# A change to a kernel

A Trainium2 kernel in raw Bass. Each change is traced through the code before it is run; then its result is given, and at the end why.

## The inputs

From the reference program:

~~~python
D_MODEL = 1024
BATCH = 1
SEQ = 256
DEPTH = 2
CHUNK = 64
EPS = 1e-6
ROPE_BASE = 10000.0
RET_HEADS = 4
RET_DIM = 128
RET_VDIM = 128
ATT_HEADS = 8
ATT_DIM = 64
ATT_LEFT_CHUNKS = 8
REL_CLIP = 128
REL_SIZE = CHUNK - 1 + REL_CLIP + 1
SB_HEADS = 16
SB_DIM = 64
SB_BLOCK = 128
N_EXPERTS = 16
N_GROUPS = 4
TOP_K = 2
D_EXPERT = 512
N_EVEN = (DEPTH + 1) // 2
N_ODD = DEPTH // 2
RET_W = RET_HEADS * RET_DIM
RET_VW = RET_HEADS * RET_VDIM
ATT_W = ATT_HEADS * ATT_DIM
EVEN_IN = 2 * RET_W + 2 * RET_VW + 3 * ATT_W
EVEN_MIX = RET_VW + ATT_W
EVEN_SPLITS = (RET_W, 2 * RET_W, 2 * RET_W + RET_VW, 2 * RET_W + 2 * RET_VW,
               2 * RET_W + 2 * RET_VW + ATT_W, 2 * RET_W + 2 * RET_VW + 2 * ATT_W)
SB_W = SB_HEADS * SB_DIM
ODD_IN = 3 * SB_W
HEAD_DIM = 64
N_A_LAYERS = DEPTH // 2
N_B_LAYERS = DEPTH - N_A_LAYERS
MEM_LEN = 256
MEM_HEADS = 4
MEM_W = MEM_HEADS * HEAD_DIM
RWKV_HEADS = (D_MODEL - MEM_W) // HEAD_DIM
RWKV_W = RWKV_HEADS * HEAD_DIM
BLOCK = 128
def setup_inputs(seed=0):
    out = dict(first_inputs(seed))
    for name, value in second_inputs(seed + 1).items():
        if name != "x":
            out[name + "_2"] = value
    return out
def setup_inputs(seed=0):
    import zlib
    import numpy as np
    out = dict(_drawn_inputs(seed))
    spreads = {}
    factors = {'att_q_norm_g': 8.0,
     'att_k_norm_g': 3.64,
     'ffn_pre_norm_2': 4.765,
     'mix_norm_2': 3.517,
     'ffn_post_norm_2': 5.769,
     'mem_norm_2': 8.0,
     'mem_q_norm_2': 8.0,
     'mem_k_norm_2': 8.0,
     'a_w_up_2': 5.368,
     'a_a0_2': 3.176,
     'a_kk_scale_2': 64.0,
     'a_k_a_2': 6.016,
     'a_lnx_g_2': 52.633,
     'a_lnx_b_2': 64.0,
     'b_q_norm_2': 8.0,
     'kv_norm_2': 22.355,
     'kv_k_norm_2': 21.697,
     'rel_bias_2': 17.36}
    for name, (base, spread) in spreads.items():
        noise = np.random.default_rng([zlib.crc32(name.encode()), seed]).standard_normal(out[name].shape)
        drawn = base * np.exp(spread * noise) if base else spread * noise
        out[name] = __import__('jax').numpy.asarray(drawn.astype(out[name].dtype))
    for name, factor in factors.items():
        out[name] = (out[name] * factor).astype(out[name].dtype)
    return out
~~~

## The kernel

This version passes the check below. Parts that the changes do not touch are left out, as marked.

~~~python
from contextlib import ExitStack
import math
import numpy as np
import concourse.bass as bass
from concourse import mybir
F32 = mybir.dt.float32
F32R = mybir.dt.float32r
BF16 = mybir.dt.bfloat16
U32 = mybir.dt.uint32
I32 = mybir.dt.int32
ALU = mybir.AluOpType
ACT = mybir.ActivationFunctionType
AX = mybir.AxisListType
P = 128
T = 256
NT = T // P
# ... lines 17 to 23 left out
CHUNK = 64
# ... lines 25 to 55 left out
ADA_ENDS = [sum(KD * len(js) for js in ADA_ROWS[:s + 1]) for s in range(len(ADA_ROWS))]
# ... lines 57 to 110 left out
class Plan:
# ... lines 112 to 122 left out
    def add(self, kind, what, free, slot=None, parts=1):
# ... lines 124 to 136 left out
    def gemm(self, name, width, deep=KD, feat=(), between=()):
        g = dict(base=self.gemm_chunks, n=-(-width // 512), width=width, pieces=[], parts=[], split=self.split, deep=deep)
        between = list(between)
        for c in range(g["n"]):
# ... lines 141 to 143 left out
            parts = [(lo, cols, k0, ks) for lo in range(0, w, cols) for k0 in range(0, deep, ks)]
# ... lines 145 to 158 left out
    def swiglu(self, name, n):
        first = len(self.pieces)
# ... lines 161 to 219 left out
PL = plan()
STAGES = {**PL.gemms, **PL.swi}
NORMS = ["n_mem", "n_even", "n_moe0", "n_odd", "n_moe1", "n_pre0", "n_mix0", "n_post0", "n_kv", "n_mix1", "n_post1"]
SHIFTED = ["n_even", "n_moe0", "n_odd", "n_moe1"]
# ... lines 224 to 229 left out
HT, XN, PROJ, ROWS, WORK = 0, 2048, 4096, 11264, 15360
# ... lines 231 to 236 left out
NORM_OF = {"n_moe0": "even_out", "n_odd": "moe0", "n_moe1": "odd_out", "n_pre0": "moe1", "n_mix0": "pre0",
           "n_post0": "a_out", "n_kv": "post0", "n_mix1": "pre1", "n_post1": "b_out"}
STREAMED = list(NORM_OF)
def squares(nm):
    if nm not in STREAMED:
        return [(t, 0, D, 0, None) for t in range(NT)]
    src = NORM_OF[nm]
# ... lines 244 to 259 left out
def build(nc, a, out):
    ctx = ExitStack()
    with ctx:
        def sb(name, shape, dt=F32):
            return ctx.enter_context(nc.sbuf_tensor(name, shape, dt))
        sems = {}
        def sem(name):
            if name not in sems:
                sems[name] = ctx.enter_context(nc.semaphore(name))
            return sems[name]
        scratch_bias = nc.dram_tensor("bias_rows", [20, 512], F32, kind="Internal").ap()
# ... lines 271 to 280 left out
        keep = sb("keep", [P, a["c_keep"].shape[1]])
# ... lines 282 to 286 left out
        cact = sb("cact", [P, KD])
        tiny = sb("tiny", [P, 184])
        gains64 = sb("gains64", [P, 8, 64])
        router_w = sb("router_w", [P, KD, NE])
        router_b = sb("router_b", [P, NE])
        order_i = sb("order_i", [P, 4], I32)
# ... lines 293 to 298 stand in the diff
            if len(dims) == 2:
                return v.rearrange("p (a b) -> p a b", a=dims[0])
            if len(dims) == 3:
                return v.rearrange("p (a b c) -> p a b c", a=dims[0], b=dims[1])
            return v
        off = 0
        K = {}
# ... lines 306 to 312 left out
        acc_0 = [view(PROJ, PIECE), view(ROWS, PIECE), view(ROWS + PIECE, PIECE)]
        grow = [[view(ROWS + 2048 * l + 1024 * j, D) for j in range(2)] for l in range(2)]
        def piece(n):
            s = PL.pieces[n]["slot"]
            return ring[:, s * PIECE:(s + 1) * PIECE] if s < RAW else view(PROJ + PIECE * (s - RAW), PIECE)
        rwkv_par = ring[:, 0:2 * PIECE]
        def bc(ap, shape):
            return ap.to_broadcast(shape)
# ... lines 321 to 333 left out
        memx = view(PROJ + 2048, NT, D)
        mem_h = [view(PROJ + 4096, KD, T), view(WORK + 5376, KD, T)]
# ... lines 336 to 358 left out
        for nm, first, last in (("n_pre0", 4, 3), ("n_post0", 4, None), ("n_post1", 4, None), ("n_odd", None, 3), ("n_mix0", None, 3),
                                ("n_mix1", None, 3)):
            src_ = NORM_OF[nm]
            if first is None:
                first = 2 * (PL.gemms[{"n_odd": "odd_in", "n_mix0": "a_in", "n_mix1": "b_q"}[nm]]["base"] % 4)
# ... lines 364 to 410 left out
        slots_a, slots_b = view(HT, KD, T), view(PROJ + ADA_W, KD, P)
# ... lines 412 to 425 left out
        q_mem_a = view(PROJ + 5120, NT, 256)
        F = view(PROJ, SHIFT_TILES, T)
        sh_tmp = [view(PROJ + 5632 + 260 * i, 260) for i in range(4)]
        W = [view(WORK + 1536 * i, 6, T) for i in range(6)]
        Wf = [view(WORK + 1536 * i, 1536) for i in range(6)]
        Fr, Fk, Fv = F[:, 0:6, :], F[:, 6:12, :], F[:, 12:18, :]
# ... lines 432 to 434 left out
        q_mem_t = view(PROJ + 5632, 2, T)
        mem_p = [view(XN, 2, T), view(XN + 1280, 2, T)]
        mem_pt = [view(PROJ + 6144 + 512 * i, 512) for i in range(2)]
        e_up, e_down = view(ROWS, 1536), view(ROWS + 1536, 6, T)
        key_norm = W[5][0:12, 0, :]
        head_spread = view(ROWS, 768)[0:12]
        v_tok, b_tok, k_tok = (view(WORK + 1536 * i, NT, 768) for i in range(3))
        TT = pool[:, ROWS:ROWS + 1536].rearrange("p (i m n) -> p i m n", i=6, m=4)
# ... lines 443 to 455 stand in the diff
        state = pool[:, WORK + 7680:WORK + 8832].rearrange("p (c i n) -> p c i n", c=3, i=6)
        y_r = xn[:, :, 0:768]
        yc = view(WORK + 4608, NT, 768)
        y_add = rwkv_par[:, 0:1536].rearrange("p (t n) -> p t n", t=NT)
        kd_t = view(PROJ, 6, T)
        v_d = view(PROJ + 1536, NT, 768)
        kd = view(WORK, NT, 768)
        q_d = view(PROJ + 3072, NT, D)
        qd_t = view(PROJ + 5120, 8, T)
# ... lines 465 to 467 left out
        def job(kind, h, t):
            half = slice(64 * (h % 2), 64 * (h % 2) + 64)
            halves = [slice(64 * e, 64 * e + 64) for e in range(2)]
            qs, n = slice(P * t, P * t + P), P * (t + 1)
# ... lines 472 to 551 left out
        def _(sp):
# ... lines 553 to 562 left out
            def load(n, src, k):
                s = PL.pieces[n]["slot"]
                sp.dma_start(piece(n).rearrange("p (k n) -> p k n", k=k), src).then_inc(sem(f"landed{s}"), 16)
            def static_piece(n):
# ... lines 567 to 571 left out
                if kind == "ada":
                    src = a["ada_w"][0].rearrange("(p t) n -> p (t n)", t=KD)
                    load(n, src[:, what * PIECE:(what + 1) * PIECE].unsqueeze(1), 1)
                elif kind == "gemm":
                    name, o, cols, k0, ks = what
                    src = {"even_in": a["even_w_in"][0], "even_out": a["even_w_out"][0], "odd_in": a["odd_w_in"][0],
# ... lines 578 to 580 left out
                elif kind == "rwkv":
                    for m, (o, src) in enumerate((
# ... lines 583 to 586 left out
                        sp.dma_start(rows[:, o:o + src.shape[1]], src).then_inc(sem("rwkv_in"), 16)
# ... lines 588 to 590 left out
            def moe(name):
# ... lines 592 to 594 left out
                for n in range(m["first"], m["first"] + 6 * NE):
# ... lines 596 to 602 left out
                    if kind in ("pgate", "pup", "pdown"):
                        w = a[{"pgate": "exp_w_gate", "pup": "exp_w_up", "pdown": "exp_w_down"}[kind]]
                        dst = piece(n).rearrange("p (k e n) -> p k e n", k=2, e=2)
                        for e in range(2):
                            src = w[layer, 4 * group[3] + 2 * c + e]
                            if kind == "pdown":
                                src = src[P * half:P * half + P, :].rearrange("p (h n) -> p h n", h=2)
                            else:
                                src = src.rearrange("(k p) n -> p k n", p=P)[:, 2 * half:2 * half + 2, :]
                            sp.dma_start(dst[:, :, e, :], src).then_inc(sem(f"landed{pc['slot']}"), 16)
# ... lines 613 to 632 left out
        def _(pl):
            pl.dma_start(cact[:, :], a["c"].rearrange("a (p t) -> p (a t)", t=KD)).then_inc(sem("c_in"), 16)
            def mem_weights(layer, half):
                src = a["mem_w_kv_2"][layer].rearrange("(k p) n -> p k n", p=P)[:, 4 * half:4 * half + 4, :]
                pl.dma_start(mem_w[layer][half], src).then_inc(sem("mem_w1" if layer else f"mem_w0{half}"), 16)
# ... lines 638 to 666 left out
            def toeplitz(dst, row, t):
                n = P * (t + 1)
                src = bass.AP(tensor=scratch_bias.tensor, offset=row * 512 + 128 - P * t, ap=[[1, P], [1, n]])
# ... lines 670 to 709 left out
            for n in range(ADA_ENDS[1], ADA_ENDS[2], 2):
                first = (n - ADA_ENDS[1]) // 2
                if first == 0:
                    pl.wait_ge(sem("mod_cols"), 3)
                elif first == 1:
                    pl.wait_ge(sem("norm_xn"), 2 * NORMS.index("n_odd") + 2)
                elif first == 2:
# ... lines 717 to 724 left out
            for n in range(ADA_ENDS[2], ADA_ENDS[3]):
                if n > ADA_ENDS[2] + 1:
                    pl.wait_ge(sem("ada1_used"), n - 1)
                ada_load(n)
            pl.wait_ge(sem("x_new"), 4)
            pl.wait_ge(sem("mem_out"), 64)
# ... lines 731 to 736 stand in the diff
            pl.wait_ge(sem("w_used"), PL.done_at[PL.gemms["b_q"]["base"]])
            for g in range(3):
                for h in range(4):
                    for t in range(NT):
                        toeplitz(bias_dil(g, h, t), 8 + 4 * g + h, t).then_inc(sem("bias_in"), 16)
# ... lines 742 to 744 left out
        def flat(v):
            return v if len(v.shape) == 2 else v.rearrange("p a b -> p (a b)")
        def blocks_tok(src, tiles, dst):
            s = [src(j, t) for j in range(tiles) for t in range(NT)]
            return [(s[4 * b:4 * b + 4], dst(2 * b, min(2, tiles - 2 * b))) for b in range(-(-tiles // 2))]
        def blocks_feat(srcv, dst):
            s = [srcv[:, i, P * t:P * t + P] for t in range(NT) for i in range(6)]
            return [(s[4 * b:4 * b + 4], dst[:, 512 * b:512 * b + 512]) for b in range(3)]
        def into(v):
            return lambda j, n: flat(v[:, j:j + n, :])
        TRS = {
# ... lines 756 to 760 left out
            "rw_v": blocks_feat(Fv, flat(v_tok)),
            "rw_kk": [([W[3][:, i, P * t:P * t + P] for t in range(NT) for i in (2 * b, 2 * b + 1)],
                       kk_tok[:, :, T * b:T * b + T]) for b in range(3)],
            "rw_b": blocks_feat(W[5], flat(b_tok)),
            "rw_k": blocks_feat(Fk, flat(k_tok)),
# ... lines 766 to 781 left out
        def _(pe):
            def transposes(nm, *ready):
                for r in ready:
                    pe.wait_ge(sem(r[0]), r[1])
                for i, (srcs, _) in enumerate(TRS[nm]):
                    B = TR_BASE[nm] + i
# ... lines 788 to 836 left out
            def gemm(nm, beside=None):
# ... lines 838 to 846 left out
                for c in range(g["n"]):
# ... lines 848 to 854 left out
                    for lo, cols, k0, ks in g["parts"][c]:
# ... lines 856 to 858 left out
                        if kind in ("feat", "shift"):
                            for f in range(2):
                                fs, dst = slice(P * f, P * f + P), bank(pair + lo // 256)[:, T * f:T * f + T]
# ... lines 862 to 867 left out
                        else:
                            for t in range(NT):
                                ts, dst = slice(P * t, P * t + P), bank(pair + t)[:, lo:lo + cols]
# ... lines 871 to 1135 left out
            def moe(nm):
# ... lines 1137 to 1313 left out
                def expert_down(e):
# ... lines 1315 to 1317 left out
                    for half in range(2):
# ... lines 1319 to 1321 left out
                        for f in range(2):
                            hh, hl = (z[:, e % 2].rearrange("p a b -> p (a b)")[:, P * (2 * half + f):P * (2 * half + f) + P]
                                      for z in (hid_hi, hid_lo))
                            for h in range(2):
                                o, hs = bank(6 + h), slice(512 * h, 512 * h + 512)
                                first, last = e % 4 == 0 and half == 0 and f == 0, e % 4 == 3 and half == 1 and f == 1
# ... lines 1328 to 1384 left out
            for s in range(2, 11):
# ... lines 1386 to 1396 left out
                if s >= 3:
# ... lines 1398 to 1403 left out
                    if 1 <= p <= 6:
                        turn_, first = (p - 1) // 2, KD * (p % 2)
# ... lines 1406 to 1474 left out
            for t in range(NT):
                for i in range(6):
                    m = pe.matmul(bank(0)[:, 12 * t + 2 * i:12 * t + 2 * i + 2], W[4][:, i, P * t:P * t + P],
                                  rk_cols[:, i, :], start=True, stop=True)
            m.then_inc(sem("rw_bonus_ps"), 1)
# ... lines 1480 to 1483 left out
            halves = [slice(64 * e, 64 * e + 64) for e in range(2)]
            eye = par[:, 3584:3648]
            four_eye = eye.unsqueeze(1).to_broadcast([P, 4, CHUNK])
            def chunk_products(g, banks, left, right, swapped=False):
                for s in range(2):
                    for t in range(NT):
                        for q in range(2):
                            tk, o = slice(P * t + 64 * q, P * t + 64 * q + 64), P * s + 64 * t
                            for e in range(2):
                                m = pe.matmul(bank(banks[e])[halves[1 - q if swapped else q], o:o + 64], left[halves[e], 2 * g + s, tk],
                                              right[halves[e], 2 * g + s, tk], start=True, stop=True)
                                m_last[e] = m
            m_last = [None, None]
            def first_level(g):
                for s in range(2):
                    pe.matmul(bank(2 + 2 * s)[:, 0:T], ident, four_eye, start=True, stop=False, skip_group_check=True)
                chunk_products(g, (0, 1), W[3], W[5])
# ... lines 1501 to 1507 stand in the diff
            first_level(0)
            for g in range(3):
                for l in range(6):
                    for s in range(2):
                        i = 2 * g + s
# ... lines 1513 to 1515 left out
                        if l == 0:
                            for q in range(2):
                                pe.matmul(bank(2 + 2 * s)[halves[1 - q], 0:T], eye[halves[q]], flat(t_x[s])[halves[q]], start=False,
# ... lines 1519 to 1524 left out
                        for m4 in range(4):
                            cols = slice(64 * m4, 64 * m4 + 64)
                            if 0 < l < 5:
                                for q in range(2):
                                    m = pe.matmul(bank(2 + 2 * s)[halves[1 - q], cols], TT[halves[q], i, m4, :],
                                                  t_x[s][halves[q], m4, :], start=False, stop=l == 4, skip_group_check=True)
                                    if m4 == 3:
                                        m.then_inc(sem("rw_t_ps"), 1)
                            for q in range(2):
                                m = pe.matmul(bank(3 + 2 * s)[halves[q], cols], t_x[s][halves[q], m4, :],
                                              TT[halves[q], i, m4, :] if l else eye[halves[q]], start=False, stop=l == 5,
                                              skip_group_check=True)
                                if m4 == 3:
# ... lines 1538 to 1569 stand in the diff
                    if l == 5 and g < 2:
                        first_level(g + 1)
            pe.wait_ge(sem("rw_tt0"), 18)
            pe.wait_ge(sem("rw_tt1"), 18)
            pe.wait_ge(sem("rw_u"), 6)
            y_ps, begun = bank(0, 3), set()
            def first(b, half):
# ... lines 1577 to 1579 left out
            for i in range(7):
                if i < 6:
                    if i > 0:
                        pe.wait_ge(sem("rw_bk"), i)
                    for w, left in enumerate((W[5], Fk)):
                        for t in range(NT):
                            for q in range(2):
                                tk, o = slice(P * t + 64 * q, P * t + 64 * q + 64), P * w + 64 * t
                                for e in range(2):
                                    m = pe.matmul(bank(4 + e)[halves[q], o:o + 64], left[halves[e], i, tk],
                                                  Fr[halves[e], i, tk], start=True, stop=True)
                                    m_last[e] = m
                    for m in m_last:
# ... lines 1593 to 1595 left out
                    for m4 in range(4):
                        t, o = m4 % 2, 128 * i + 64 * (m4 // 2)
                        for w, right in enumerate((kk_tok, U)):
                            for hq in halves:
                                m = pe.matmul(bank(3)[hq, P * m4 + 64 * w:P * m4 + 64 * w + 64], TT[hq, i, m4, :],
                                              right[hq, t, o:o + 64], start=True, stop=True)
                                m_last[hq.start // 64] = m
                    for m in m_last:
# ... lines 1604 to 1667 left out
            m_last[0].then_inc(sem("pe_rows"), 1)
# ... lines 1669 to 1671 left out
            m_last[0].then_inc(sem("rw_y_ps"), 1)
# ... lines 1673 to 1717 left out
        def _(act):
# ... lines 1719 to 1729 left out
            def mem_moved(l):
# ... lines 1731 to 1733 left out
                act.activation(mem_keys_tok[:, l], ps[:, :, 0:256], ACT.Copy).then_inc(sem("mem_moved"), 1)
# ... lines 1735 to 1798 left out
            def gemm(nm, last=None, first=None, after=None):
# ... lines 1800 to 1803 left out
                for c in range(g["n"]):
                    G = g["base"] + c
                    kind, dst = gemm_dst(nm, c)
# ... lines 1807 to 1828 left out
                    if kind == "copy":
                        d = dst[:, 0, :]
                        act.activation(d, ps[:, 0:d.shape[1]], ACT.Copy).then_inc(sem("ev_act"), 1)
# ... lines 1832 to 1838 left out
                    elif kind == "shift":
                        for f in range(4):
# ... lines 1841 to 1844 left out
                            act.activation(tmp[:, 1:T + 1], bank(2 * (G % 4) + f // 2)[:, T * (f % 2):T * (f % 2) + T],
                                           ACT.Copy, scale=rcols[:, n:n + 1]).then_inc(sem("shift_mu"), 1)
                    if 2 * c + 4 < count:
                        split_piece(nm, 2 * c + 4, 2 * c + 4)
            def transposes(nm):
                for i, (srcs, dst) in enumerate(TRS[nm]):
                    B = TR_BASE[nm] + i
                    if B % 2 == 0:
                        act.wait_ge(sem("tr_done"), B + 1)
                        src = bank(4 + B % 4)[:, 0:P * len(srcs)]
                        act.activation(dst, src if len(dst.shape) == 2 else src.rearrange("p (t n) -> p t n", t=NT),
                                       ACT.Copy).then_inc(sem("tr_act"), 1)
            def even_turned(nm, some):
                for i in some:
                    B = TR_BASE[nm] + i
# ... lines 1860 to 1862 left out
            def heads_squares(n, parts):
                for dst, v in zip(SQUARED[n], parts):
                    act.activation(dst, v, ACT.Square).then_inc(sem("heads_sq"), 1)
# ... lines 1866 to 1876 left out
            def mix_split(nm, blocks):
                for i in blocks:
                    b, at = MIX[nm][i]
                    act.wait_ge(sem("mix_ps"), MIX_BASE[nm] + i + 1)
                    act.activation(flat(h_hi[:, 2 * b:2 * b + 2, :]), bank(at), ACT.Copy).then_inc(sem("h_split_hi"), 1)
            def swiglu(nm, beside=None):
# ... lines 1883 to 1887 left out
                def low(kind, c, out_):
                    b = 4 if kind == "gate" else 6
                    act.wait_ge(sem("w_used"), U0 + FFN_AT[kind, c] + 1)
                    act.activation(out_, psum[:, b:b + 2, T:2 * T], ACT.Copy).then_inc(sem("low_moved"), 1)
# ... lines 1892 to 1904 left out
            def attention(kind, beside=None):
                jobs, base = JOBS[kind], JOB_BASE[kind]
                probs, probs_t = probs_of(kind)
                for j in range(len(jobs) + 1):
                    J = base + j
                    if j < len(jobs):
# ... lines 1911 to 1915 left out
                        src, segs = logits(j, groups), len(groups[0])
                        dst = probs[j % 2]
# ... lines 1918 to 1934 left out
            def row_moved(n, b):
                act.wait_ge(sem("mod_rows"), n)
                act.activation(grow[1][n - 3], bank(b, 2), ACT.Copy).then_inc(sem("mod_rows_in"), 1)
# ... lines 1938 to 1944 left out
            def even_first(c):
# ... lines 1946 to 1952 left out
                if c == 6:
                    for i in range(2):
                        act.wait_ge(sem("ret_pv"), i + 1)
                        act.activation(xn[:, :, T * i:T * i + T].rearrange("p t (h n) -> p h t n", n=P),
                                       bank(4 + i).rearrange("p (h t n) -> p h t n", h=2, t=NT), ACT.Copy).then_inc(sem("ret_moved"), 1)
# ... lines 1958 to 1968 left out
            def beside_att(j):
                if j == 0:
                    act.wait_ge(sem("mod_rows"), 1)
                    act.activation(grow[0][0], bank(6, 2), ACT.Copy).then_inc(sem("mod_rows_in"), 1)
# ... lines 1973 to 1985 left out
            def router(layer):
                act.wait_ge(sem("router_ps"), layer + 1)
                act.activation(rt_sc, bank(4)[:, 0:2 * NE], ACT.Sigmoid).then_inc(sem("router_sig"), 1)
                if layer == 0:
                    act.wait_ge(sem("mod_rows"), 2)
                    act.activation(grow[0][1], bank(0, 2), ACT.Copy).then_inc(sem("mod_rows_in"), 1)
                act.wait_ge(sem("comb_ps"), 2 * layer + 1)
                act.activation(flat(comb_b[:, 0:2, :]), bank(6), ACT.Copy).then_inc(sem("side_act"), 1)
            def moe(nm, norm_nm):
# ... lines 1995 to 2010 left out
                def pair_turned(q):
                    act.wait_ge(sem("pair_hid"), 9 * layer + 4 * q + 3)
                    act.activation(pair_hid_t[q], bank(6), ACT.Copy).then_inc(sem("pair_hid"), 1)
                def pair_out():
                    act.wait_ge(sem("pair_used"), 24 * layer + 24)
                    act.activation(pair_y, bank(6, 2), ACT.Copy).then_inc(sem("pair_hid"), 1)
                for n in range(3):
                    split(n)
                for c in range(WIDE):
# ... lines 2020 to 2025 left out
                    if c == 0:
                        split(3)
                        act.wait_ge(sem("sel_T_ps"), 2 * layer + 1)
                        act.activation(flat(sel_t[:, 0:2, :]), bank(6), ACT.Copy).then_inc(sem("side_act"), 1)
# ... lines 2030 to 2055 left out
                def turned(e):
                    act.wait_ge(sem("hid_turned"), SPARSE * layer + e + 1)
                    act.activation(flat(hid_hi[:, e % 2]), bank(2), ACT.Copy).then_inc(sem("hid_round"), 1)
# ... lines 2059 to 2095 left out
            for s in range(2, 11):
                if s < 8:
                    soft(s)
                if 2 <= s <= 9:
# ... lines 2100 to 2103 left out
                    act.activation(sb_a[p % 3], psum[:, 2 * (p % 3):2 * (p % 3) + 2, 0:384], ACT.Exp).then_inc(sem("sb_exp"), 1)
                if s >= 3:
                    p = s - 3
                    act.wait_ge(sem("sb_pv"), 2 * p + 2)
                    act.activation(h_hi[:, p, :], bank(6 + p % 2)[:, 0:T], ACT.Copy).then_inc(sem("h_split_hi"), 1)
# ... lines 2109 to 2123 left out
            def low_parts():
# ... lines 2125 to 2127 left out
                for i in range(6):
                    m = act.activation(W[4][:, i, :], Fk[:, i, :], ACT.Square, scale=rcols[:, 32 + i:33 + i])
# ... lines 2130 to 2132 left out
            for i in range(6):
                m = act.activation(W[0][:, i, :], bank(i // 2)[:, T * (i % 2):T * (i % 2) + T], ACT.Sigmoid,
                                   bias=rcols[:, 20 + i:21 + i])
            m.then_inc(sem("rw_sig"), 1)
            for i in range(6):
                m = act.activation(W[1][:, i, :], bank(3 + i // 2)[:, T * (i % 2):T * (i % 2) + T], ACT.Sigmoid,
# ... lines 2139 to 2144 left out
            for n in range(3):
                m = act.activation(flat(gate)[:, 512 * n:512 * n + 512], bank((7, 0, 1)[n]), ACT.Copy)
# ... lines 2147 to 2149 left out
            for i in range(6):
                m = act.activation(W[4][:, i, :], W[1][:, i, :], ACT.Identity, scale=rcols[:, 38 + i:39 + i],
# ... lines 2152 to 2158 left out
                elif j == 2:
                    act.activation(e_up, Wf[2], ACT.Exp, scale=DECAY).then_inc(sem("rw_dec"), 1)
                elif j == 3:
                    act.activation(flat(e_down), Wf[2], ACT.Exp, scale=-DECAY).then_inc(sem("rw_dec"), 1)
            attention("mem0", decays)
            for nm in ("rw_v", "rw_kk", "rw_b", "rw_k"):
# ... lines 2165 to 2174 stand in the diff
                    for s in range(2):
                        i = 2 * g + s
                        if l < 5:
                            act.wait_ge(sem("rw_t_ps"), 20 * g + 4 * l + 2 * s + 2)
                            act.activation(flat(t_t[s]), bank(2 + 2 * s)[:, 0:T], ACT.Copy).then_inc(sem("rw_t"), 1)
                        if s == 1:
                            act.wait_ge(sem("rw_tt_ps"), 24 * g + 4 * l + 4)
                            act.activation(flat(TT[:, i]), bank(5)[:, 0:T], ACT.Copy).then_inc(sem("rw_tt1"), 1)
                    if l == 3:
                        for s in range(2):
                            i = 2 * g + s
                            act.wait_ge(sem("rw_u_ps"), 2 * i + 2)
                            act.activation(U[:, :, P * i:P * i + P].rearrange("p t (e n) -> p t e n", e=2),
                                           bank(6 + s)[:, 0:T].rearrange("p (e t n) -> p t e n", e=2, t=NT), ACT.Copy)\
# ... lines 2189 to 2191 left out
            for i in range(7):
                if i < 6:
                    act.wait_ge(sem("rw_gh_ps"), 2 * i + 2)
                    src = bank(3).rearrange("p (e t w n) -> p w t e n", e=2, t=NT, w=2)
                    for w, dst in enumerate((neg_g[i % 2], neg_h[i % 2])):
                        m = act.activation(dst.rearrange("p t (e n) -> p t e n", e=2), src[:, w], ACT.Copy, scale=-1.0)
                    m.then_inc(sem("rw_gh"), 1)
                if i >= 1:
# ... lines 2200 to 2202 left out
                    cols = slice(64 * j, 64 * j + 64)
                    act.activation(turn[:, :, 0:3:2, cols], bank(6)[:, 0:T].rearrange("p (w c n) -> p w c n", w=2, c=2),
                                   ACT.Copy)
                    act.activation(turn[:, :, 1, cols], bank(7)[:, 0:T].rearrange("p (w n) -> p w n", w=2)[:, :, 0:64],
                                   ACT.Copy).then_inc(sem("rw_b"), 1)
# ... lines 2208 to 2210 left out
            act.activation(y_r[:, 0, :], bank(0, 3)[:, 0:768], ACT.Copy).then_inc(sem("rw_y"), 1)
# ... lines 2212 to 2251 left out
        def _(dve):
# ... lines 2253 to 2277 left out
            def norm(nm):
# ... lines 2279 to 2300 left out
                for k in range(KD):
                    gain = NGAIN[nm][:, k:k + 1]
                    dve.wait_ge(sem("norm_T"), 8 * n + k + 1)
                    if nm in SHIFTED:
                        m4 = 4 * SHIFTED.index(nm) + k // 2 + 1
# ... lines 2306 to 2309 left out
                        dve.wait_ge(sem("norm_act" if k % 2 else "norm_dve"), m4)
# ... lines 2311 to 2316 left out
            def gemm(nm, then=None, first=None, beside=None):
# ... lines 2318 to 2321 left out
                for c in range(g["n"]):
# ... lines 2323 to 2325 left out
                    kind, dst = gemm_dst(nm, c)
# ... lines 2327 to 2340 left out
                    if kind == "copy":
                        d = dst[:, 1, :]
                        dve.tensor_copy(d, ps[:, 0:d.shape[1]]).then_inc(sem("ev_dve"), 1)
# ... lines 2344 to 2382 left out
            def transposes(nm):
                for i, (srcs, dst) in enumerate(TRS[nm]):
                    B = TR_BASE[nm] + i
                    if B % 2 == 1:
                        dve.wait_ge(sem("tr_done"), B + 1)
                        src = bank(4 + B % 4)[:, 0:P * len(srcs)]
# ... lines 2389 to 2427 left out
            def attention(kind, beside=None):
                jobs, base = JOBS[kind], JOB_BASE[kind]
                for j in range(len(jobs) + 2):
# ... lines 2431 to 2438 left out
                    if j >= 2:
# ... lines 2440 to 2444 left out
                        dve.tensor_tensor(o.rearrange("p (g d) -> p g d", g=n),
                                          bank(6 + j % 2)[:, 0:64 * n].rearrange("p (g d) -> p g d", g=n),
                                          bc(erec[:, j % 2, 0:n].unsqueeze(2), [P, n, 64]), ALU.mult).then_inc(sem("att_o"), 1)
# ... lines 2448 to 2463 left out
            def swiglu(nm, then=None, beside=None):
# ... lines 2465 to 2470 left out
                def gate_sum(c):
                    dve.wait_ge(sem("low_moved"), 2 * (L0 + c) + 1)
                    h = hid[c % 2]
                    dve.tensor_tensor(h, h, psum[:, 4:6, 0:T], ALU.add).then_inc(sem("hid_part"), 1)
# ... lines 2475 to 2513 left out
            def mod_cols(layer, halves, n):
                dve.wait_ge(sem("mod_cols"), n)
                ps = bank((0, 2, 3)[n - 1])
                for j in halves:
                    cols = ps[:, 0 if layer else 2 * KD * j:2 * KD if layer else 2 * KD * j + 2 * KD]
                    dst = mcols[:, layer, 2 * j:2 * j + 2].rearrange("p j k -> p (j k)")
# ... lines 2520 to 2950 left out
            def prepare(j):
# ... lines 2952 to 2954 left out
                elif j == 1:
                    dve.wait_ge(sem("rw_sig"), 3)
                    step(dve.tensor_tensor(flat(Fk), flat(Fk), Wf[4], ALU.mult))
                elif j == 2:
                    dve.tensor_tensor(Wf[4], flat(Fr), flat(Fk), ALU.mult).then_inc(sem("rw_prepared"), 1)
# ... lines 2960 to 2967 left out
            for i in range(6):
                m = dve.scalar_tensor_tensor(
                    out=W[3][:, i, :], in0=Fk[:, i, :], scalar=rcols[:, 32 + i:33 + i],
# ... lines 2971 to 2976 left out
            dve.tensor_tensor(flat(Fk), flat(Fk), e_up, ALU.mult).then_inc(sem("rw_scaled"), 1)
# ... lines 2978 to 2981 left out
            for c in range(4):
                m = dve.tensor_copy(pend[:, :, c:c + 1], e_down[:, :, 64 * c + 63:64 * c + 64])
            dve.wait_ge(sem("rw_bonus_ps"), 1)
            dve.tensor_copy(bonus, bank(0)[:, 0:24]).then_inc(sem("rw_scaled"), 1)
            transposes("rw_k")
            levels = par[:, 3072:3456].rearrange("p (l n) -> p l n", l=6)
# ... lines 2988 to 2997 stand in the diff
                        if l == 0:
                            dve.wait_ge(sem("rw_x_ps"), 22 * g + 2)
                            src = psum[:, 0:2, P * s:P * s + P].rearrange("p e (t n) -> p e t n", t=NT)
                            dst, mask = t_x[s].rearrange("p (e t) n -> p e t n", e=2), over(levels[:, 0, :], 2, NT)
                        else:
                            dve.wait_ge(sem("rw_x_ps"), 22 * g + 4 * l + 2 * s)
                            src, dst, mask = tiles(bank(s)[:, 0:T]), t_x[s], over(levels[:, l, :], 4)
                        dve.tensor_tensor(dst, src, mask, ALU.mult).then_inc(sem("rw_x"), 1)
# ... lines 3006 to 3016 stand in the diff
                    dve.wait_ge(sem("rw_bk_ps"), 2 * i + 2)
                    dve.tensor_tensor(out_m[i % 2].rearrange("p e w t n -> p e (w t) n"),
                                      psum[:, 4:6, 0:T].rearrange("p e (m n) -> p e m n", m=4), over(inc, 2, 4), ALU.mult)\
                       .then_inc(sem("rw_bk"), 1)
                if i >= 1:
                    dve.wait_ge(sem("rw_turn_ps"), 2 * i)
                    r_t = Fr[:, i - 1, :].rearrange("p (t q n) -> p q t n", t=NT, q=2)
                    dve.tensor_tensor(r_t, r_t, psum[:, 6:8, 256:384].rearrange("p q (t n) -> p q t n", t=NT), ALU.add)\
                       .then_inc(sem("rw_r"), 1)
                if i < 2:
                    by_head = y_add[:, i, :].rearrange("p (h d) -> p h d", h=12)
                    step(dve.tensor_tensor(by_head, v_tok[:, i, :].rearrange("p (h d) -> p h d", h=12),
                                           bc(hss[:, 12 * i:12 * i + 12].unsqueeze(2), [P, 12, 64]), ALU.add))
                    step(dve.tensor_tensor(by_head, by_head, bc(bonus[:, 12 * i:12 * i + 12].unsqueeze(2), [P, 12, 64]), ALU.mult))
# ... lines 3031 to 3040 left out
            for c in range(3):
                if c > 0:
                    dve.wait_ge(sem("rw_s_ps"), 2 * c)
                src = bank(3 + c)[:, 0:384] if c else turn[:, 1, 0, :]
                dve.tensor_tensor(state[:, c], src.rearrange("p (i n) -> p i n", i=6),
                                  bc(pend[:, :, c:c + 1], [P, 6, 64]), ALU.mult).then_inc(sem("rw_state"), 1)
            for t in range(NT):
                cols, out_t = slice(12 * t, 12 * t + 12), yc[:, t, :]
# ... lines 3049 to 3055 left out
                step(dve.tensor_tensor(by_head, by_head, bc(hrstd[:, cols].unsqueeze(2), [P, 12, 64]), ALU.mult))
# ... lines 3057 to 3123 left out
~~~

## The check

Each version is built for the chip and then run in the instruction-level simulator with its race detector on. The run must end, and the outputs must be finite and agree with the reference within bounds. A version can fail by a data race, a semaphore race, a deadlock, NaN or inf, wrong values, a read of memory that it has not written, or a refusal by the build. The simulator fills memory that was never written with NaN and refuses most reads of bytes that still belong to an earlier tile. The race detector takes semaphore waits and drains, with what follows from them, as order. Queue order serves between TensorE's matmuls and transposes, except in the row-tile case below; on another engine it does not order a compute instruction's write after an earlier compute instruction's read, whatever the distance. It also counts as data races, when nothing orders them, two engines on one PSUM bank and 32-partition quadrant, reads included; two matmuls from different row tiles of one tiling mode into one bank and quadrant; and two Pool instructions in which different Q7 cores both read or both write the same 16 partitions, the cores being counted from each operand's start partition. A wait on an engine's compute instruction covers its earlier compute instructions. Most reads of SBUF or PSUM bytes last written under another tensor's name are refused, padding included.

## Change 1, to the kernel above

~~~diff
--- before.py
+++ after.py
@@ -293,6 +293,9 @@
         psum = ctx.enter_context(nc.psum_tensor("psum", [P, 8, 512], F32))
         def bank(b, n=1):
             return psum[:, b, :] if n == 1 else psum[:, b:b + n, :].rearrange("p b n -> p (b n)")
+        def both(first, second):
+            return bass.AP(tensor=first.tensor, offset=first.offset,
+                           ap=[first.ap[0], [second.offset - first.offset, 2], *first.ap[1:]])
         def view(off, *dims):
             n = int(np.prod(dims))
             v = pool[:, off:off + n]
@@ -443,13 +446,14 @@
         U = view(WORK + 6144, NT, 768)
         gate = view(HT, NT, 768)
         kk_tok = xn[:, :, 0:768]
-        t_lt = [[view(PROJ + 3072 + 512 * r + 256 * s_, 4, CHUNK) for s_ in range(2)] for r in range(2)]
-        t_t = [view(PROJ + 4096 + 256 * s_, 4, CHUNK) for s_ in range(2)]
-        t_x = [view(PROJ + 4608 + 256 * s_, 4, CHUNK) for s_ in range(2)]
-        t_m = [view(PROJ + 5120 + 256 * s_, 4, CHUNK) for s_ in range(2)]
+        t_lt = [[view(PROJ + 3072 + 1024 * r + 512 * s_, 4, P) for s_ in range(2)] for r in range(2)]
+        t_t = [view(PROJ + 5120 + 256 * s_, 4, CHUNK) for s_ in range(2)]
+        t_x = [view(PROJ + 5632 + 256 * s_, 4, CHUNK) for s_ in range(2)]
+        t_m = [view(PROJ + 6144 + 512 * s_, 4, P) for s_ in range(2)]
+        t_lt_all, t_m_all = view(PROJ + 3072, 16, P), view(PROJ + 6144, 8, P)
         turn = pool[:, ROWS + 1536:ROWS + 3840].rearrange("p (w c n) -> p w c n", w=2, c=3)
-        neg_g = [view(PROJ + 5632 + 512 * r, NT, P) for r in range(2)]
-        neg_h = [view(PROJ + 5888 + 512 * r, NT, P) for r in range(2)]
+        neg_g = [view(PROJ + 3072 + 512 * r, NT, P) for r in range(2)]
+        neg_h = [view(PROJ + 3328 + 512 * r, NT, P) for r in range(2)]
         out_m = [
             pool[:, WORK + 4608 + 512 * r:WORK + 5120 + 512 * r].rearrange("p (e w t n) -> p e w t n", e=2, w=2, t=NT)
             for r in range(2)]
@@ -731,6 +735,11 @@
             pl.dma_start(view(ROWS + 3072, 1024), scratch_mem[0]).then_inc(sem("mem_in"), 16)
             pl.wait_ge(sem("norm_T"), 8 * (NORMS.index("n_mix0") + 1))
             pl.dma_start(rw_reset, a["c_reset"]).then_inc(sem("route_in"), 16)
+            pl.wait_ge(sem("rw_bonus_ps"), 1)
+            pl.memset(t_lt_all[0:64, :, 0:64], 0.0)
+            pl.memset(t_lt_all[64:P, :, 64:P], 0.0)
+            pl.memset(t_m_all[0:64, :, 64:P], 0.0)
+            pl.memset(t_m_all[64:P, :, 0:64], 0.0).then_inc(sem("rw_lt"), 1)
             pl.wait_ge(sem("x_new"), 7)
             pl.dma_start(view(ROWS + 3072, 1024), scratch_mem[1]).then_inc(sem("mem_in"), 16)
             pl.wait_ge(sem("x_new"), 8)
@@ -1501,7 +1510,15 @@
                 for m in m_last:
                     m.then_inc(sem("rw_x_ps"), 1)
             def later(g):
-                chunk_products(g, (6, 7), W[5], W[3], swapped=True)
+                for s in range(2):
+                    i = 2 * g + s
+                    for t in range(NT):
+                        for q in range(2):
+                            tk, o = slice(P * t + 64 * q, P * t + 64 * q + 64), 256 * s + 128 * t + 64 * q
+                            for e in range(2):
+                                m = pe.matmul(bank(6 + e)[:, o:o + 64], both(Fk[halves[e], i, tk], W[5][halves[e], i, tk]),
+                                              W[3][halves[e], i, tk], start=True, stop=True)
+                                m_last[e] = m
                 for m in m_last:
                     m.then_inc(sem("rw_l_ps"), 1)
             later(0)
@@ -1538,32 +1555,21 @@
                                     m.then_inc(sem("rw_tt_ps"), 1)
                     if l < 5:
                         if l == 0:
-                            pe.wait_ge(sem("rw_lt"), 2 * g + 2)
+                            pe.wait_ge(sem("rw_lt"), 4 * g + 5)
                         for s in range(2):
                             pe.wait_ge(sem("rw_t"), 10 * g + 2 * l + s + 1)
                             for m4 in range(4):
-                                for q in range(2):
-                                    m = pe.matmul(bank(s)[halves[q], 64 * m4:64 * m4 + 64], t_lt[g % 2][s][halves[1 - q], m4, :],
-                                                  t_t[s][halves[1 - q], m4, :], start=True, stop=True)
-                                    m_last[q] = m
-                            for m in m_last:
-                                m.then_inc(sem("rw_x_ps"), 1)
-                    if l == 0:
-                        chunk_products(g, (6, 7), Fk, W[3])
-                        for m in m_last:
-                            m.then_inc(sem("rw_l_ps"), 1)
+                                m = pe.matmul(bank(s)[:, 64 * m4:64 * m4 + 64], t_lt[g % 2][s][:, m4, :], t_t[s][:, m4, :],
+                                              start=True, stop=True)
+                            m.then_inc(sem("rw_x_ps"), 2)
                     if l == 2:
                         pe.wait_ge(sem("rw_m"), 2 * g + 2)
                         for s in range(2):
                             i = 2 * g + s
                             for m4 in range(4):
-                                for hq in halves:
-                                    v = v_tok[hq, m4 % 2, P * i + 64 * (m4 // 2):P * i + 64 * (m4 // 2) + 64]
-                                    m = pe.matmul(bank(6 + s)[hq, 64 * m4:64 * m4 + 64], t_m[s][hq, m4, :], v,
-                                                  start=True, stop=True)
-                                    m_last[hq.start // 64] = m
-                            for m in m_last:
-                                m.then_inc(sem("rw_u_ps"), 1)
+                                v = v_tok[:, m4 % 2, P * i + 64 * (m4 // 2):P * i + 64 * (m4 // 2) + 64]
+                                m = pe.matmul(bank(6 + s)[:, 64 * m4:64 * m4 + 64], t_m[s][:, m4, :], v, start=True, stop=True)
+                            m.then_inc(sem("rw_u_ps"), 2)
                     if l == 4 and g < 2:
                         pe.wait_ge(sem("rw_u"), 2 * g + 2)
                         later(g + 1)
@@ -2165,10 +2171,12 @@
                 transposes(nm)
             halves = [slice(64 * e, 64 * e + 64) for e in range(2)]
             def later(g):
-                act.wait_ge(sem("rw_l_ps"), 4 * g + 2)
+                act.wait_ge(sem("rw_l_ps"), 2 * g + 2)
                 for s in range(2):
-                    act.activation(t_lt[g % 2][s].rearrange("p (e t) n -> p e (t n)", e=2),
-                                   psum[:, 6:8, P * s:P * s + P], ACT.Copy).then_inc(sem("rw_lt"), 1)
+                    dst = t_lt[g % 2][s].rearrange("p (e t) n -> p e t n", e=2)
+                    src = psum[64:P, 6:8, T * s:T * s + T].rearrange("p e (t q n) -> p e t q n", t=NT, q=2)
+                    for q in range(2):
+                        act.activation(dst[halves[1 - q], :, :, halves[q]], src[:, :, :, q, :], ACT.Copy).then_inc(sem("rw_lt"), 1)
             later(0)
             for g in range(3):
                 for l in range(6):
@@ -2988,10 +2996,12 @@
             strict, inc = par[:, 3456:3520], par[:, 3520:3584]
             def tiles(v):
                 return v.rearrange("p (m n) -> p m n", n=CHUNK)
+            halves = [slice(64 * e, 64 * e + 64) for e in range(2)]
             def over(mask, *dims):
+                parts = mask.shape[0]
                 for _ in dims:
                     mask = mask.unsqueeze(1)
-                return bc(mask, [P, *dims, CHUNK])
+                return bc(mask, [parts, *dims, CHUNK])
             for g in range(3):
                 for l in range(6):
                     for s in range(2):
@@ -3006,11 +3016,14 @@
                     dve.wait_ge(sem("rw_tt_ps"), 24 * g + 4 * l + 2)
                     dve.tensor_copy(flat(TT[:, 2 * g]), bank(3)[:, 0:T]).then_inc(sem("rw_tt0"), 1)
                     if l == 1:
-                        dve.wait_ge(sem("rw_l_ps"), 4 * g + 4)
+                        dve.wait_ge(sem("rw_l_ps"), 2 * g + 2)
                         for s in range(2):
-                            src = psum[:, 6:8, P * s:P * s + P].rearrange("p e (t n) -> p e t n", t=NT)
-                            dve.tensor_tensor(t_m[s].rearrange("p (e t) n -> p e t n", e=2), src, over(strict, 2, NT),
-                                              ALU.mult).then_inc(sem("rw_m"), 1)
+                            dst = t_m[s].rearrange("p (e t) n -> p e t n", e=2)
+                            src = psum[0:64, 6:8, T * s:T * s + T].rearrange("p e (t q n) -> p e t q n", t=NT, q=2)
+                            for q in range(2):
+                                m = dve.tensor_tensor(dst[halves[q], :, :, halves[q]], src[:, :, :, q, :],
+                                                      over(strict[0:64], 2, NT), ALU.mult)
+                            m.then_inc(sem("rw_m"), 1)
             dve.wait_ge(sem("rw_gate"), 2)
             for i in range(7):
                 if i < 6:
~~~

### Trace

1. Hunks in order.
 - `both`: builds a pattern of two runs from two slices.
 - Views: `t_lt` becomes four 4x128 tiles, `t_m` two 4x128 tiles; `t_t`, `t_x`, `neg_g`, `neg_h` move inside PROJ.
 - Pool: wait on `rw_bonus_ps`, four memsets, +1 on `rw_lt`.
 - PE `later`: products of Fk and W[5] with W[3] together, 128 output partitions in banks 6 and 7.
 - PE levels: block matmuls with K=128, increments of 2 on `rw_x_ps` and `rw_u_ps`, and one removed `chunk_products`.
 - ACT `later`: four copies, threshold `2 * g + 2`.
 - DVE: `halves`, `over` by mask size, four masked writes for t_m.

2. Space. From PROJ: t_lt takes 3072+1024r+512s_, ending at 4096+512+512=5120. t_t is 5120..5632, t_x 5632..6144, t_m 6144..7168. PROJ+7168 = 11264 = ROWS, so t_m ends exactly where TT begins. `t_lt_all` is 16*128=2048 and `t_m_all` is 8*128=1024. Both match.

3. Earlier tenants. t_lt covers Fv (3072..4608), which `"rw_v": blocks_feat(Fv, ...)` reads. t_m covers `mem_pt`, exactly 6144..7168. Formerly ACT wrote t_lt only after later(0); now Pool writes after `pl.wait_ge(sem("rw_bonus_ps"), 1)`. That increment sits on the last bonus matmul, and a wait on it covers earlier PE work. Does it follow the rw_v transposes and the mem0 attention on PE? The operand W[4] is Fr*Fk, made in `prepare` at j==2, and DVE takes `bonus` just before `transposes("rw_k")`, the last of the four sets. This puts the bonus late. The exact PE lines before it are left out, so the printed lines suggest the order without proving it. t_x over q_mem_t is written only after `rw_x_ps`, later on PE.

4. neg_g/neg_h now lie at 3072..4096, over t_lt[0]. ACT writes them after `rw_gh_ps`, from PE matmuls issued after the last t_lt[0] read (g=2, l=4). That wait orders the write. The later tenant q_d belongs to the b layer, after the RWKV block.

5. Can the Pool wait block something the bonus needs? The next Pool lines wait for x_new 7 and 8. NORM_OF's order makes x_new 4 moe1, 6 a_out and 7 post0; the bonus precedes a_out. The DMAs for mix0 (`rw_reset`) are issued before the new wait. No cycle appears.

6. Pool cores. The memsets cover partitions 0-63, 64-127, 0-63, 64-127. Counted from the start partition, each pair on the same rows uses the same cores, so no two cores write one 16-partition group among these four. Memset is an allowed Pool operation in SBUF. The sole increment, on the fourth, covers the first three by the check's rule.

7. `both(Fk[halves[e], i, tk], W[5][halves[e], i, tk])`. Both are slices of `pool` at the same partitions. The difference is (15360+7680)-(4096+1536)=17408 elements; the pattern is 64 partitions, [17408,2], [1,64], giving 128 columns. The SBUF page of the Trainium skill says a step of 32768 overflows the 16-bit field; 17408 fits. A later dim must not change partition: the step stays within one row of `pool`, since W[5] ends at WORK+9216 of that tensor. The three-dimensional stationary operand has the right element count; the Trainium skill does not say that a matmul refuses it.

8. PSUM placement. o=256s+128t+64q: s=0,t=0,q=0 gives 0; s=1,t=0,q=1 gives 320; the last is 448, ending at 512. Each matmul stays in one bank. Row tile e writes bank 6+e alone, so two row tiles never share a bank in this loop. The later u matmuls have K=128 and are not of that tiling mode. Rows 0-63 hold Fk products, rows 64-127 W[5] products.

9. ACT reads `psum[64:P, 6:8, ...]` and writes `dst[halves[1 - q], :, :, halves[q]]`: q=0 to rows 64-127, columns 0-63; q=1 to rows 0-63, columns 64-127. Pool zeroes precisely the complementary blocks, so memset and copy touch disjoint bytes. The source is the (e,t,q,n) split of 256 columns, shape [64,2,2,64] on both sides. Starts at 0 and 64 differ between input and output, each aligned to a quadrant.

10. DVE reads `psum[0:64, 6:8]`, quadrants 0-1, while ACT reads quadrants 2-3 of those banks. The PSUM page measured different quadrants clean, so the concurrent reads do not collide. `over(strict[0:64], 2, NT)` gives [64,2,2,64], equal to source and destination. One input is PSUM, one SBUF. The lower mask half now also serves q=1; whether the halves of `strict` are equal rests on constants not printed, though one triangular mask per chunk is what both halves need.

11. Algebra. Old output half q was t_lt[half 1-q].T @ t_t[half 1-q]. The new t_lt has columns of half q nonzero only in rows of half 1-q, so K=128 yields the same sum plus zeros. t_m is block diagonal: half q to half q, as before. t_t is copied over all 128 partitions, and v_tok is complete, so zeros meet finite values.

12. Counts. rw_lt: 1+4 per g; PE waits 5, 9, 13, each needing every increment issued so far, Pool's included. ACT cannot run ahead, as its later(g+1) needs rw_l_ps 2g+4. rw_l_ps: +2 per later, totals 2, 4, 6; both readers wait 2g+2. rw_x_ps: first_level 2, then 2 per s over five levels, 22 per g; DVE at l=1,s=0 waits 4 = 2+2, and at g=1,l=5,s=1 waits 44, which is 22+2+20. rw_u_ps after i is 2i+2, as ACT waits. rw_m is 2 per g, its last write covering q=0.

13. Increments of 2. The skill overview says compute semaphores go by 1, while `then_inc` takes a value. Is 2 refused? No printed line or page shows a refusal; "by 1" stands beside DMA's 16 as the usual unit. This remains a small build risk.

14. Reuse. The u matmuls overwrite banks 6 and 7 at l==2 after rw_lt (ACT reads done) and `rw_m >= 2 * g + 2` (DVE reads done). later(g+1) waits rw_u 2g+2, so ACT has emptied them. t_m for g=1 is written after rw_l_ps 4, issued behind the g=0 u matmuls; t_lt[0] for g=2 after rw_l_ps 6, behind g=0's levels. The removed Fk product had its only wait at `4 * g + 4`, which was rewritten. Fk is scaled before rw_k, hence before later(0).

15. Weighing. No definite fault was found. Remaining risks, by first meeting: the build on the 3-D stationary operand or the increment of 2; then the Pool memset over Fv if the hidden PE order placed the bonus before rw_v. The riskiest new access is that memset, closed as far as printed by `pl.wait_ge(sem("rw_bonus_ps"), 1)`. The forecast is a pass.

Verdict before the run: it passes the check (chance of passing: 77 in 100).

### Result

The version was refused by the build.

~~~text
AssertionError: matmul: the stationary operand (lhsT) lowers to [[24576, 64], [17408, 2], [1, 64]], which must be a [K, M] pattern with exactly one free dimension (got 3 dims including the partition dim); slice or rearrange lhsT so its free dims merge (the compiler back end: "RHS AP can only have one free dimension")
  line 3134, in kernel: build(nc, ins, out)
  line 790, in build: @block.tensor
  line 1524, in _: later(0)
  line 1519, in later: m = pe.matmul(bank(6 + e)[:, o:o + 64], both(Fk[halves[e], i, tk], W[5][halves[e], i, tk]),
~~~

## Trying a fix

The build refuses the stationary operand `both(Fk[halves[e], i, tk], W[5][halves[e], i, tk])`. Its pattern is `[[24576, 64], [17408, 2], [1, 64]]`: partitions, then two free dims. Two runs of 64 with starts 17408 apart cannot merge into one free dim of 128, so steps 7 and 15, which met this operand, weighed it wrongly. The change's new matmul in `later` set it off. The repair must load each run as its own [64, 64] stationary operand, with the Fk products still in rows 0-63 and the W[5] products in rows 64-127 of `bank(6 + e)`, columns from `o`. Swapping the operands would instead transpose the products that ACT and DVE read. `both` has no other printed use and goes. The other new matmuls have stationary operands with one free dim.

~~~diff
--- before.py
+++ after.py
@@ -294,7 +294,4 @@
         def bank(b, n=1):
             return psum[:, b, :] if n == 1 else psum[:, b:b + n, :].rearrange("p b n -> p (b n)")
-        def both(first, second):
-            return bass.AP(tensor=first.tensor, offset=first.offset,
-                           ap=[first.ap[0], [second.offset - first.offset, 2], *first.ap[1:]])
         def view(off, *dims):
             n = int(np.prod(dims))
@@ -1517,7 +1514,8 @@
                             tk, o = slice(P * t + 64 * q, P * t + 64 * q + 64), 256 * s + 128 * t + 64 * q
                             for e in range(2):
-                                m = pe.matmul(bank(6 + e)[:, o:o + 64], both(Fk[halves[e], i, tk], W[5][halves[e], i, tk]),
-                                              W[3][halves[e], i, tk], start=True, stop=True)
-                                m_last[e] = m
+                                for w, left in enumerate((Fk, W[5])):
+                                    m = pe.matmul(bank(6 + e)[halves[w], o:o + 64], left[halves[e], i, tk],
+                                                  W[3][halves[e], i, tk], start=True, stop=True)
+                                    m_last[e] = m
                 for m in m_last:
                     m.then_inc(sem("rw_l_ps"), 1)
~~~

Each stationary operand is now 64 partitions by 64 contiguous elements. Row tile e still writes only bank 6+e, the two outputs lie in different quadrants, and each `m_last[e]` is the last product of its row tile, so `rw_l_ps` still rises by 2 per call. The bytes that ACT and DVE read keep their places. Remaining risks are the Pool memset over Fv, whose order against the rw_v transposes rests on left-out lines, and the increments of 2, which the build has not yet reached. Chance of passing: 77 in 100.

The patched version passed the check.

The run confirms that the separate stationary operands build and that the increments of 2 are accepted; it met no race at the Pool memset. The patched version was not run on a chip. The patch cures the fault. It gives up only the joint product of Fk and W[5]: two matmuls with 64 output rows each replace one with 128. No other printed place needs mending.

## Why change 1 failed

The rule comes from the message: lhsT must be a [K, M] pattern with exactly one free dimension, so two runs merge only where the outer step equals the length of the inner run, here 64. Before the change, `chunk_products` kept to it by passing one slice at a time, `left[halves[e], 2 * g + s, tk]`, whose only free dim is 64 elements.

On a chip. The build refuses this version, so no program exists and nothing reaches a chip.

The trace in hindsight. Step 7 formed the right pattern and tested the 16-bit field, the row of `pool` and the element count. It then took legality from the lack of a known refusal.

The assumption was that a stationary operand may have as many free dims as any other. The printed code gave a reason to doubt that. The stationary operands shown, such as `left[halves[e], 2 * g + s, tk]` and `t_lt[g % 2][s][:, m4, :]`, have one free dim. The operand with two, `four_eye`, is passed as the moving one.

Step 15 did rank this operand among the build risks but still forecast a pass. The other build risk, in step 13, was empty: the patched version keeps `m.then_inc(sem("rw_x_ps"), 2)`. The Pool memset of step 15 also stands unchanged in the patched version, which meets no race there in the simulator.

To carry over. When a change hands a matmul a new access pattern as lhsT, whether hand-built, sliced or rearranged, write out its [step, count] pairs and check that the free dims merge into one. A right element count and a step that fits its field do not settle that.
